# A change to a kernel

A Trainium2 kernel in raw Bass. Each change is traced through the code before it is run; then its result is given, and at the end why.

## The inputs

From the reference program:

~~~python
D_MODEL = 1024
BATCH = 1
SEQ = 512
DEPTH = 1
HG_WIDTH = D_MODEL // 2
HG_HEAD_DIM = 128
HG_HEADS = HG_WIDTH // HG_HEAD_DIM
ML_WIDTH = D_MODEL - HG_WIDTH
ML_V_DIM = 128
ML_HEADS = ML_WIDTH // ML_V_DIM
ML_QK_DIM = ML_V_DIM // 2
D_MIX = HG_WIDTH + ML_WIDTH
CONV_WIDTH = 4
D_FF = 2816
CHUNK = 64
EPS = 1e-6
SPLIT_SIZES = (HG_WIDTH, HG_WIDTH, HG_WIDTH, HG_WIDTH,
               ML_HEADS * ML_QK_DIM, ML_HEADS * ML_QK_DIM,
               ML_WIDTH, ML_WIDTH,
               ML_HEADS, ML_HEADS)
D_IN = 4 * HG_WIDTH + 2 * ML_HEADS * ML_QK_DIM + 2 * ML_WIDTH + 2 * ML_HEADS
DEPTH_2 = 2
MEM_LEN = 256
SGU_BLOCK = 128
A_GROUPS = 4
A_WIDTH = D_MODEL // 2
A_GROUP_DIM = A_WIDTH // A_GROUPS
POOL_WINDOWS = (2, 4, 8, 16)
B_WIDTH = D_MODEL // 2
B_GROUP_DIM = B_WIDTH // len(POOL_WINDOWS)
C_WIDTH = D_MODEL
CONV_K = 3
XATTN_HEADS = 4
XATTN_HEAD_DIM = D_MODEL // XATTN_HEADS
D_FF_2 = ((8 * D_MODEL // 3 + 127) // 128) * 128
FFN_CONV_K = 3
LN_EPS = 1e-5
def setup_inputs(seed=0):
    out = dict(first_inputs(seed))
    for name, value in second_inputs(seed + 1).items():
        if name != "x":
            out[name + "_2"] = value
    return out
def setup_inputs(seed=0):
    import zlib
    import numpy as np
    out = dict(_drawn_inputs(seed))
    spreads = {}
    factors = {'conv_b': 4.13,
     'sgu_ln_g_2': 6.784,
     'sgu_ln_b_2': 24.619,
     'sgu_b_2': 3.022,
     'ffn_conv_b_2': 8.0,
     'pool_scale_2': 3.492}
    for name, (base, spread) in spreads.items():
        noise = np.random.default_rng([zlib.crc32(name.encode()), seed]).standard_normal(out[name].shape)
        drawn = base * np.exp(spread * noise) if base else spread * noise
        out[name] = __import__('jax').numpy.asarray(drawn.astype(out[name].dtype))
    for name, factor in factors.items():
        out[name] = (out[name] * factor).astype(out[name].dtype)
    return out
~~~

## The kernel

This version passes the check below. Parts that the changes do not touch are left out, as marked.

~~~python
import concourse.bass as bass
from concourse import mybir
from contextlib import ExitStack
P = 128
T = 512
D = 1024
KD = D // P
FF = 2816
KF = FF // P
MEM = 256
NT = T // P
HEADS = 4
CHUNK = 128
FULL = 16 * P
LEVELS = (64, 32, 16, 8, 4, 2, 1)
# ... lines 16 to 21 left out
U0, UNITS, IN0, USED0, _u, _in, _used = {}, {}, {}, {}, 0, 0, 0
# ... lines 23 to 35 left out
RMS_SECOND = {n: NT * i for i, n in enumerate(["start", "down0", "mixout"])}
# ... lines 37 to 46 left out
def build(nc, a):
    f32, f32r, u32 = mybir.dt.float32, mybir.dt.float32r, mybir.dt.uint32
    ACT, ALU, AX = mybir.ActivationFunctionType, mybir.AluOpType, mybir.AxisListType
    V, S, G = nc.vector, nc.scalar, nc.gpsimd
    ctx = ExitStack()
    with ctx:
        KB = 1024
# ... lines 54 to 59 left out
        a_hi = at("a_hi", [P, KD, T], f32r, X0 + 16 * KB)
        a_lo = at("a_lo", [P, KD, T], f32r, X0 + 32 * KB)
# ... lines 62 to 70 left out
        eps6, eps5, one, primed, eps24 = (small[:, n:n + 1] for n in range(5))
# ... lines 72 to 76 left out
        def arena(name, shape, dt, kb):
            return at(name, shape, dt, A0 + kb * KB)
# ... lines 79 to 95 left out
        scores = arena("scores", [P, HEADS, T], f32, 24)
        q_fm = arena("q_fm", [P, HEADS, T], f32, 32)
        Gc = arena("Gc", [P, HEADS, T], f32, 40)
        q_dec = arena("q_dec", [P, HEADS, T], f32, 40)
        k_fm = arena("k_fm", [P, HEADS, T], f32, 48)
        sigm = arena("sigm", [P, 2, NT, MEM], f32, 48)
        lev = [arena(f"lev{n}", [P, HEADS, T], f32, kb) for n, kb in enumerate((64, 56, 0))]
# ... lines 103 to 114 left out
        masks = arena("masks", [P, 8, P], u32, 96.0625)
# ... lines 116 to 121 left out
        row_nm = arena("row_nm", [HEADS, T], f32, 102.5)
        sel = arena("sel", [HEADS, HEADS, P], f32, 104.5)
        hgate = arena("hgate", [P, HEADS, T], f32, 24)
# ... lines 125 to 131 stand in the diff
        pool = [arena(f"pool{n}", [P, 4, PAD + T], f32, 16 + 8.5 * n) for n in range(3)]
        ab_rows = arena("ab_rows", [P, 3, T], f32, 42)
        ws_t = arena("ws_t", [P, 4, P], f32, 48)
# ... lines 135 to 141 left out
        yc = arena("yc", [P, KD, T], f32, 8)
# ... lines 143 to 156 left out
        bank = ctx.enter_context(nc.psum_tensor("bank", [P, 8, T], f32))
# ... lines 158 to 162 left out
        gemm_done = sem("gemm_done")
# ... lines 164 to 188 left out
        a_hi_k = sem("a_hi_k")
# ... lines 190 to 197 left out
        conv_done = sem("conv_done")
        h_hi_done = sem("h_hi_done")
        h_done = sem("h_done")
# ... lines 201 to 207 stand in the diff
            mlstm_gate hgrn_input logf_ready cum_decay keys_fm rest_decay q_decay
            chunk_decay level_exp hgrn_square hgrn_rms sgu_v sgu_u sgu_std
            pool_in mem_hi_done c_gate c_conv_start mem_kv attn_q attn_exp
            probs_t c_columns mlstm_arg mlstm_p mlstm_masked mlstm_y lb_diff
            gate_w_lo mconv_done c_row neg_m_row neg_bm_row forget_ready keys_tm
            keys_decayed level_diff level_ready scores_taken states_ready hgrn_y sgu_stats
# ... lines 214 to 216 left out
        def gemm_at(name, u, m=1):
            return 2 * (IN0[name] + u) + m + 1
        def unit_used(g):
# ... lines 220 to 223 left out
            if u == UNITS[name] - 1:
                return y_done, Y0[name] + NT
            return out_used, USED0[name] + u + 1
        def freed(name, u):
# ... lines 228 to 230 left out
            if kind == "mixin":
                if u < 6:
                    return SIG["hgrn_input"], u + 1
                if u < 8:
# ... lines 235 to 241 stand in the diff
                return SIG["mem_kv"], 8 * n + u + 1
            return (SIG["c_product"], u + 1) if u < 8 else (SIG["c_y"], u - 7)
        def place(name, k):
            return (k + HEADS) % KD if name == "about" else k
        def hi_at(name, k=KD - 1):
            return GEN[name] + place(name, k) + 1
        def low_at(name, k):
            return (a_odd if k % 2 else a_even), GEN[name] // 2 + place(name, k) // 2 + 1
        SCORE_AT = {0: (5, 0), 1: (6, 0), 2: (7, 0), 3: (6, 3 * P)}
# ... lines 251 to 256 stand in the diff
            return slice(t * P, (t + 1) * P)
        def pair(b):
# ... lines 259 to 263 left out
        def _(sp):
            def stream(phase, first=0, last=None):
                for u in range(first, UNITS[phase] if last is None else last):
# ... lines 267 to 289 left out
            for n, (dst, src) in enumerate([(wg_raw[:, :, :], a["w_gates"]), (lbt[:, :, :], a["lb_rows"]),
                                            (sel[:, :, :], a["sel"]), (gbias[0:HEADS, :], a["gate_bias"])]):
                sp.dma_start(dst, src).then_inc(mix_in[n], 16)
            sp.dma_start(masks[:, :, :], a["masks"]).then_inc(mask_in, 16)
# ... lines 294 to 303 left out
            for n, (dst, src) in enumerate([(ab_rows[:, :, :], a["ab_rows"]), (ws_t[:, :, :], a["ws_t"]),
                                            (pool_w[:, :, :], a["pool_w"]), (inv_cnt[:, :, :], a["inv_cnt"])]):
                sp.dma_start(dst, src).then_inc(ab_in[n], 16)
# ... lines 307 to 343 left out
        def _(gp):
            def low_odd(gen, src, hi=a_hi, lo=a_lo):
                for k in (5, 7, 1, 3) if gen == "about" else (1, 3, 5, 7):
                    gp.wait_ge(a_hi_k, hi_at(gen, k))
                    G.tensor_tensor(lo[:, k, :], src(k), hi[:, k, :], ALU.subtract).then_inc(a_odd, 1)
            for l, hs in enumerate(LEVELS):
# ... lines 350 to 357 left out
                g, d = blocks(Gc, hs), blocks(lev[l % 3], hs)
                mid = g[:, :, 0, hs - 1:hs].broadcast_to([P, HEADS * T // (2 * hs), hs])
                G.tensor_tensor(d[:, :, 1, :], g[:, :, 1, :], mid, ALU.subtract)
                G.tensor_tensor(d[:, :, 0, :], mid, g[:, :, 0, :], ALU.subtract).then_inc(SIG["level_diff"], 1)
# ... lines 362 to 368 stand in the diff
            low_odd("wo1", lambda k: o32[:, k % 2, :], o_hi, o_lo)
        @block.tensor
        def _(pe):
            mm = nc.tensor.matmul
            PARTS = ((w_hi, a_hi), (w_lo, a_hi), (w_hi, a_lo))
# ... lines 374 to 376 left out
            def feature_tile(name, u, m, cols, b=None):
                s = (U0[name] + u) % SLOTS
                b = 2 * (u % 2) if b is None else b
                for k in range(KD):
                    for j, (w, act_in) in enumerate(PARTS):
                        c0 = (m * KD + k) * P
# ... lines 383 to 385 left out
            def feature_units(name, first, last):
                for u in range(first, last):
                    pe.wait_ge(w_split, U0[name] + u + 1)
                    bank_wait(name, u)
                    for m in range(2):
                        feature_tile(name, u, m, slice(0, T)).then_inc(gemm_done, 1)
            def head_units(name, gen):
# ... lines 393 to 408 left out
                for u in range(2):
                    for m in range(2):
                        feature_tile(name, u, m, late).then_inc(gemm_done, 1)
            def token_tile(name, u, t):
                s, b = (U0[name] + u) % SLOTS, 2 * (u % 2) + t // 2
                c0 = (t % 2) * 256
# ... lines 415 to 426 left out
            def turn(gen, t):
                src = x if gen not in RMS_SECOND else xn
# ... lines 429 to 438 left out
            def rows_part(name, u, t, acts, k_of, first, last):
                s = (U0[name] + u) % SLOTS
                hi, lo = acts
                for r in range(2):
                    k = k_of(u) + r
                    for n in range(2):
                        c0 = r * D + n * T
                        for j, (w, act_in) in enumerate(((w_hi, hi), (w_lo, hi), (w_hi, lo))):
                            done = mm(bank[:, 2 * t + n, :], act_in[:, k, tok(t)], w[:, s, c0:c0 + T],
                                      start=(first and r == 0 and j == 0), stop=(last and r == 1 and j == 2))
                return done
# ... lines 450 to 514 left out
                    token_tile("mixin", u, 2 * m)
                    token_tile("mixin", u, 2 * m + 1).then_inc(gemm_done, 1)
                else:
                    feature_tile("mixin", u, m, slice(0, T)).then_inc(gemm_done, 1)
# ... lines 519 to 537 left out
            def mlstm_scores(h):
# ... lines 539 to 547 left out
                mm(bank[:, 4, :], sel[:, h, :], row_nm[:, :], start=True, stop=True).then_inc(SIG["mlstm_m_mm"], 1)
                for s in (0, 1, 3, 2):
                    if s == 2 and h:
                        pe.wait_ge(SIG["mlstm_y"], h)
                    b, c0 = SCORE_AT[s]
                    mm(bank[:, b, c0:c0 + T - s * P], k[:, s * P:(s + 1) * P], q[:, s * P:T],
                       start=True, stop=True).then_inc(SIG["mlstm_scores_mm"], 1)
            def mlstm_values(h):
# ... lines 556 to 558 left out
                for n in range(NT):
                    c0 = (n % 2) * (P + 1)
# ... lines 561 to 589 left out
            def state_adds():
# ... lines 591 to 593 left out
                for n in range(NT - 1):
                    for h in range(HEADS):
                        last = mm(bank[:, 4 + n, h * P:(h + 1) * P], kdec[:, n, h * P:(h + 1) * P],
                                  v_tm[:, n, h * P:(h + 1) * P], start=True, stop=True)
                last.then_inc(SIG["state_add_mm"], 1)
            def level_scores(l):
# ... lines 600 to 615 stand in the diff
                pe.wait_ge(SIG["q_decayed"], 1)
                for n in range(NT):
                    for h in range(HEADS):
                        c0 = n * P
                        last = mm(bank[:, 4 + n, h * P:(h + 1) * P], scores[:, h, c0:c0 + P],
                                  v_tm[:, n, h * P:(h + 1) * P], start=True, stop=(n == 0))
                        if n:
                            last = mm(bank[:, 4 + n, h * P:(h + 1) * P], q_dec[:, h, c0:c0 + P],
# ... lines 624 to 632 left out
            def mixer():
                pe.wait_ge(a_lo_tok, TURN0["down0"] + 2)
                for u in range(2):
                    pe.wait_ge(w_split, U0["mixin"] + u + 1)
                    token_tile("mixin", u, 0)
                    if u:
                        turn("down0", 3)
                    token_tile("mixin", u, 1)
                    if not u:
                        turn("down0", 2)
                for t in (2, 3):
                    pe.wait_ge(a_lo_tok, TURN0["down0"] + t + 1)
                    for u in range(2):
                        last = token_tile("mixin", u, t)
                        if t == 3:
                            last.then_inc(gemm_done, 2)
# ... lines 649 to 670 left out
                pe.wait_ge(SIG["rows_taken"], 1)
# ... lines 672 to 693 left out
                piece(13, 0)
                mlstm_turn(1)
                mlstm_scores(2)
# ... lines 697 to 703 stand in the diff
                    pe.wait_ge(*low_at("mixout", 2 * u))
                    pe.wait_ge(*low_at("mixout", 2 * u + 1))
                ready(0)
                pe.wait_ge(*freed("mixin", 12))
                pe.wait_ge(*freed("mixin", 13))
# ... lines 709 to 734 left out
            def memory_unit(phase, u):
# ... lines 736 to 742 left out
                for m in range(2):
# ... lines 744 to 752 left out
                    last.then_inc(gemm_done, 1)
# ... lines 754 to 895 left out
        def _(act):
            links = [0]
            split_to = [0]
            def link(ins):
                links[0] += 1
                ins.then_inc(act_link, 1)
                act.wait_ge(act_link, links[0])
            def split_upto(g):
                for u in range(split_to[0], min(g + 1, N_UNITS)):
                    act.wait_ge(w_loaded[u % SLOTS], 16 * (u // SLOTS + 1))
                    S.activation(w_hi[:, u % SLOTS, :], raw[:, u % SLOTS, :], ACT.Copy).then_inc(w_hi_done, 1)
                    split_to[0] = u + 1
            def prime_sqrt():
                S.activation(primed, one, ACT.Sqrt)
            def first_rms(name, t):
                half = name[0] == "d"
                act.wait_ge(y_done, Y0[name] + t + 1)
                link(S.activation(junk[:, :], bank[:, 2 * t:2 * t + 2, :].rearrange("p b c -> p (b c)"), ACT.Square,
                                  accum_out=stat[:, t, 0:1]))
                S.activation(stat[:, t, 0:1], stat[:, t, 0:1], ACT.Sqrt, scale=(4.0 if half else 1.0) / D,
                             bias=eps24 if half else eps6).then_inc(rms_first, 1)
            def second_rms(name, t):
                if name == "start":
                    act.wait_ge(x_in[t], 16)
                else:
                    act.wait_ge(x_res, RMS_FIRST[name] + t + 1)
                link(S.activation(junk[:, :], x[:, t, :], ACT.Square, accum_out=stat[:, t, 2:3]))
                S.activation(stat[:, t, 2:3], stat[:, t, 2:3], ACT.Sqrt, scale=1.0 / D,
                             bias=eps6).then_inc(rms_second, 1)
# ... lines 925 to 927 left out
            def take_turned(gen, t):
                act.wait_ge(turned, TURN0[gen] + t + 1)
                S.activation(a_hi[:, :, tok(t)], pair(turn_bank(gen, t)), ACT.Copy).then_inc(a_hi_tok, 1)
# ... lines 931 to 952 left out
            def rms_out(name, again):
                end = U0[name] + UNITS[name]
                out_begins(name)
                split_upto(end)
                first_rms(name, 0)
                if again:
                    second_rms(name, 0)
                first_rms(name, 1)
                take_turned(name, 0)
                if again:
                    second_rms(name, 1)
                first_rms(name, 2)
                take_turned(name, 1)
                if again:
                    second_rms(name, 2)
                first_rms(name, 3)
                split_upto(end + 1)
                take_turned(name, 2)
                if again:
                    second_rms(name, 3)
                split_upto(end + 2)
                take_turned(name, 3)
            def ln_out(name):
                end = U0[name] + UNITS[name]
# ... lines 977 to 1006 left out
            def mlstm_weights(h):
                for s in range(NT):
                    act.wait_ge(SIG["mlstm_arg"], 4 * h + s + 1)
                    S.activation(mp[:, s * T + s * P:(s + 1) * T], mp[:, s * T + s * P:(s + 1) * T],
                                 ACT.Exp).then_inc(SIG["mlstm_weight"], 1)
# ... lines 1012 to 1028 left out
            S.activation(w_hi[:, 0, 0:FULL // 2], raw[:, 0, 0:FULL // 2], ACT.Copy).then_inc(half_hi, 1)
            take_turned("start", 1)
            act.wait_ge(w_loaded[0], 16)
            S.activation(w_hi[:, 0, FULL // 2:FULL], raw[:, 0, FULL // 2:FULL], ACT.Copy).then_inc(w_hi_done, 1)
# ... lines 1033 to 1041 left out
            mi = U0["mixin"]
            act.wait_ge(SIG["lb_diff"], 1)
            S.activation(lb[:, :, :], lb[:, :, :], ACT.Sigmoid).then_inc(SIG["lb_sigmoid"], 1)
# ... lines 1045 to 1048 left out
            def level_exp(l):
                act.wait_ge(SIG["level_diff"], l + 1)
                S.activation(lev[l % 3][:, :, :], lev[l % 3][:, :, :], ACT.Exp).then_inc(SIG["level_exp"], 1)
            def conv_start(t):
                act.wait_ge(gemm_done, gemm_at("mixin", 6 + t // 2, t % 2))
# ... lines 1054 to 1056 left out
            def conv_silu(t):
                act.wait_ge(SIG["mconv_done"], t + 1)
                S.activation(mqk[:, t, :], mqk[:, t, :], ACT.Silu).then_inc(SIG["mqk_ready"], 1)
            def hgrn_input(u):
                act.wait_ge(gemm_done, gemm_at("mixin", u))
                if u < 2:
                    ins = S.activation(sigm[:, u, :, :], tokens(u), ACT.Sigmoid)
                elif u < 4:
                    ins = S.activation(v_tm[:, :, (u - 2) * 256:(u - 1) * 256], tokens(u), ACT.Copy)
                else:
                    ins = S.activation(q_fm[:, 2 * u - 8:2 * u - 6, :], bank[:, 2 * (u % 2):2 * (u % 2) + 2, :], ACT.Silu)
                ins.then_inc(SIG["hgrn_input"], 1)
            def mlstm_v(j):
                act.wait_ge(gemm_done, gemm_at("mixin", 8 + j))
                S.activation(mv_tm[:, :, 2 * j:2 * j + 2, 0:P],
# ... lines 1072 to 1088 stand in the diff
            act.wait_ge(SIG["forget_ready"], 2)
            S.activation(logf[:, :, :], logf[:, :, :], ACT.Ln).then_inc(SIG["logf_ready"], 1)
            split_upto(mi + 4)
            hgrn_input(2)
            split_upto(mi + 5)
            act.wait_ge(mix_in[0], 16)
            S.activation(wg_hi[:, :, :], wg_raw[:, :, :], ACT.Copy).then_inc(SIG["gate_w_hi"], 1)
            act.wait_ge(SIG["cum_decay_mm"], 1)
            S.activation(Gc[:, :, :], bank[:, 4:8, :], ACT.Copy).then_inc(SIG["cum_decay"], 1)
            act.wait_ge(SIG["cum_decay"], 1)
            S.activation(g_end[:, :], Gc[:, :, :].rearrange("p h (n c) -> p (h n) c", c=CHUNK)[:, :, CHUNK - 1],
                         ACT.Exp).then_inc(SIG["chunk_decay"], 1)
# ... lines 1101 to 1103 left out
            split_upto(mi + 7)
            act.wait_ge(SIG["rest_decay_mm"], 1)
            S.activation(rest_exp[:, :, :], bank[:, 4:8, :], ACT.Exp).then_inc(SIG["rest_decay"], 1)
            level_exp(1)
            hgrn_input(4)
            act.wait_ge(SIG["keys_transposed"], 1)
            S.activation(k_fm[:, :, :], bank[:, 4:8, :], ACT.Copy).then_inc(SIG["keys_fm"], 1)
            split_upto(mi + 8)
            hgrn_input(5)
            level_exp(2)
# ... lines 1114 to 1143 stand in the diff
            prime_sqrt()
            for n in range(NT):
                act.wait_ge(SIG["hgrn_out_mm"], n + 1)
# ... lines 1147 to 1149 left out
            split_upto(mi + 13)
            mlstm_gate(0)
            act.wait_ge(SIG["hgrn_turned"], 1)
            for h in range(HEADS):
# ... lines 1154 to 1186 stand in the diff
            split_upto(ab + 3)
            for u in (0, 1):
                act.wait_ge(gemm_done, gemm_at("ab", u))
                S.activation(pool[0][:, 2 * u:2 * u + 2, PAD:PAD + T], bank[:, 2 * u:2 * u + 2, :],
                             ACT.Copy).then_inc(SIG["pool_in"], 1)
            for u in (2, 3):
                split_upto(ab + u + 2)
                b = 2 * (u % 2)
                act.wait_ge(gemm_done, gemm_at("ab", u))
# ... lines 1196 to 1202 left out
            S.activation(mem_hi[:, :, :], mem_raw[:, :, :], ACT.Copy).then_inc(SIG["mem_hi_done"], 1)
            for u in (4, 5):
                split_upto(ab + u + 2)
                act.wait_ge(gemm_done, gemm_at("ab", u))
                S.activation(ug[:, 2 * (u - 4):2 * (u - 4) + 2, :], bank[:, 2 * (u % 2):2 * (u % 2) + 2, :],
                             ACT.Gelu_apprx_tanh).then_inc(SIG["sgu_u"], 1)
            for k in (4, 5, 6, 7, 0, 1, 2, 3):
                act.wait_ge(*((SIG["ab_ya"], k + 1) if k < 4 else (SIG["ab_yb"], k - 3)))
                src = ug[:, k, :] if k < 4 else pool[1][:, k - 4, PAD:PAD + T]
                S.activation(a_hi[:, k, :], src, ACT.Copy).then_inc(a_hi_k, 1)
            for layer in range(2):
                if layer == 1:
                    ci, cw = U0["cin"], VCOL["c_conv_w_2"]
                    for u in range(12):
# ... lines 1217 to 1221 left out
                        if u < 8:
                            b = 2 * (u % 2)
                            act.wait_ge(gemm_done, gemm_at("cin", u, 0))
                            if u >= 2:
                                act.wait_ge(SIG["c_product"], u - 2 + 1)
                            S.activation(cc[:, u % 2, :], bank[:, b, :], ACT.Copy).then_inc(SIG["c_gate"], 1)
                        if u == 9:
                            act.wait_ge(mem_in, 32)
                            S.activation(mem_hi[:, :, :], mem_raw[:, :, :], ACT.Copy).then_inc(SIG["mem_hi_done"], 1)
                        if u >= 8:
                            act.wait_ge(SIG["c_y"], u - 7)
                            for k in (2 * u - 16, 2 * u - 15):
                                S.activation(y_hi[:, k, :], yc[:, k, :], ACT.Copy).then_inc(a_hi_k, 1)
                end = ("about", "cout")[layer]
# ... lines 1236 to 1301 left out
        def _(dve):
            links = [0]
            split_to = [0]
            def link(ins):
                links[0] += 1
                ins.then_inc(dve_link, 1)
                dve.wait_ge(dve_link, links[0])
            def split_upto(g):
                for u in range(split_to[0], min(g + 1, N_UNITS)):
                    dve.wait_ge(w_hi_done, u + 1)
                    V.tensor_tensor(w_lo[:, u % SLOTS, :], raw[:, u % SLOTS, :], w_hi[:, u % SLOTS, :],
                                    ALU.subtract).then_inc(w_split, 1)
                    split_to[0] = u + 1
            def wide(t):
                return bank[:, 2 * t:2 * t + 2, :].rearrange("p b c -> p (b c)")
            def rows_ready(stage):
                dve.wait_ge(rows_in, 16 * (ROWS.index(stage) + 1))
            def add_rms(name, t):
                dve.wait_ge(rms_first, RMS_FIRST[name] + t + 1)
                link(V.reciprocal(stat[:, t, 1:2], stat[:, t, 0:1]))
                V.scalar_tensor_tensor(res[:, t % 2, :], wide(t), stat[:, t, 1:2], rows_ab[:, 0, :],
                                       ALU.mult, ALU.mult).then_inc(y_taken, 1)
                dve.wait_ge(y_taken, Y0[name] + t + 1)
                V.tensor_tensor(x[:, t, :], x[:, t, :], res[:, t % 2, :],
                                ALU.add).then_inc(x_res if name != "down1" else x_tok, 1)
            def norm_rms(name, t):
                dve.wait_ge(rms_second, RMS_SECOND[name] + t + 1)
                link(V.reciprocal(stat[:, t, 3:4], stat[:, t, 2:3]))
                if t >= 2:
                    dve.wait_ge(turned, TURN0[name] + t - 1)
                V.scalar_tensor_tensor(xn[:, t % 2, :], x[:, t, :], stat[:, t, 3:4],
                                       wide(3) if name == "start" else rows_ab[:, 1, :],
                                       ALU.mult, ALU.mult).then_inc(x_tok, 1)
# ... lines 1335 to 1349 left out
            def low_turned(gen, t):
                dve.wait_ge(a_hi_tok, TURN0[gen] + t + 1)
                V.tensor_tensor(a_lo[:, :, tok(t)], pair(turn_bank(gen, t)), a_hi[:, :, tok(t)],
                                ALU.subtract).then_inc(a_lo_tok, 1)
            def up(f):
# ... lines 1355 to 1357 left out
                for n in range(KF):
                    s, b = n % 2, 2 * (n % 2)
                    if conv:
                        c0 = 2 * (F0[f] - F0[2] + n)
# ... lines 1362 to 1374 left out
            def rms_out(name, again):
                end = U0[name] + UNITS[name]
                split_upto(end)
                rows_ready(name)
                add_rms(name, 0)
                if again:
                    norm_rms(name, 0)
                add_rms(name, 1)
                low_turned(name, 0)
                if again:
                    norm_rms(name, 1)
                add_rms(name, 2)
                low_turned(name, 1)
                if again:
                    norm_rms(name, 2)
                add_rms(name, 3)
                split_upto(end + 1)
                low_turned(name, 2)
                if again:
                    norm_rms(name, 3)
                split_upto(end + 2)
                low_turned(name, 3)
            def ln_out(name):
                end = U0[name] + UNITS[name]
# ... lines 1399 to 1425 left out
            def low_parts(gen, srcs, ks, hi=a_hi, lo=a_lo):
                for k in ks:
                    dve.wait_ge(a_hi_k, hi_at(gen, k))
                    V.tensor_tensor(lo[:, k, :], srcs(k), hi[:, k, :], ALU.subtract).then_inc(a_even, 1)
# ... lines 1430 to 1436 left out
            def mlstm_probs(h):
                for i, s in enumerate((0, 1, 3, 2)):
                    b, c0 = SCORE_AT[s]
# ... lines 1440 to 1448 left out
            def mlstm_scale(h):
# ... lines 1450 to 1457 left out
                link(V.tensor_tensor(mcol[:, 1, :], den, den, ALU.mult))
# ... lines 1459 to 1461 left out
                link(V.reciprocal(scale, mcol[:, 1, :]))
                link(V.tensor_tensor(scale, scale, den, ALU.mult))
                if h:
                    dve.wait_ge(SIG["mlstm_turned"], h)
                V.tensor_tensor(mtmp[:, :].rearrange("p (b n v) -> p b n v", b=2, n=2), halves(5)[:, :, :, 0:P],
                                scale.rearrange("p (b n) -> p b n", b=2).unsqueeze(3).broadcast_to([P, 2, 2, P]),
# ... lines 1468 to 1473 stand in the diff
            V.memset(ones[:, :], 1.0)
            V.memset(eps6, 1e-6)
            V.memset(eps5, 1e-5)
            V.memset(eps24, 4e-6)
            V.memset(one, 1.0).then_inc(consts_v, 1)
            dve.wait_ge(gain_mm, 1)
            norm_rms("start", 0)
            norm_rms("start", 1)
            low_turned("start", 0)
# ... lines 1483 to 1499 left out
            mi = U0["mixin"]
# ... lines 1501 to 1523 left out
            def conv_taps(t):
                dve.wait_ge(SIG["mconv_start"], t + 1)
                for tap in (1, 2, 3):
                    ins = V.scalar_tensor_tensor(mqk[:, t, tap:T], bank[:, t, 0:T - tap],
                                                 vec[:, cw + 4 * (3 - tap) + t:cw + 4 * (3 - tap) + t + 1],
                                                 mqk[:, t, tap:T], ALU.mult, ALU.add)
                    if tap < 3:
                        link(ins)
                    else:
                        ins.then_inc(SIG["mconv_done"], 1)
            def level_mul(l):
                hs = LEVELS[l]
                d = blocks(lev[l % 3], hs)
                dve.wait_ge(SIG["level_exp"], l + 1)
                V.tensor_tensor(d[:, :, 1, :], d[:, :, 1, :], blocks(q_fm, hs)[:, :, 1, :], ALU.mult)
                V.tensor_tensor(d[:, :, 0, :], d[:, :, 0, :], blocks(k_fm, hs)[:, :, 0, :], ALU.mult).then_inc(SIG["level_ready"], 1)
            def take_scores(l):
# ... lines 1541 to 1551 stand in the diff
            for n in (1, 2):
                for h in range(HEADS):
                    ins = V.scalar_tensor_tensor(states[:, n, h, :], states[:, n - 1, h, :],
                                                 g_end[:, h * NT + n:h * NT + n + 1],
                                                 bank[:, 4 + n, h * P:(h + 1) * P], ALU.mult, ALU.add)
                    if h == HEADS - 1 and n == 1:
                        link(ins)
            ins.then_inc(SIG["states_ready"], 1)
            split_upto(mi + 8)
# ... lines 1561 to 1597 left out
            for n in range(NT):
                dve.wait_ge(SIG["hgrn_square"], n + 1)
                ins = V.tensor_reduce(hcol[:, n, :], squares[:, n, :].rearrange("p (h v) -> p h v", h=HEADS), AX.X, ALU.add)
            ins.then_inc(SIG["hgrn_ms"], 1)
# ... lines 1602 to 1611 left out
            split_upto(mi + 13)
            dve.wait_ge(SIG["c_columns"], 1)
            def hgrn_gated(h):
                dve.wait_ge(SIG["hgate_in"], h // 2 + 1)
                dve.wait_ge(SIG["hgrn_taken"], h + 1)
                V.tensor_tensor(hgate[:, h, :], yh[:, h, :], hgate[:, h, :], ALU.mult).then_inc(SIG["hgrn_y"], 1)
            mlstm_args(0)
# ... lines 1619 to 1625 stand in the diff
            hgrn_gated(0)
            hgrn_gated(1)
            split_upto(mi + 15)
            mlstm_scale(1)
# ... lines 1630 to 1650 stand in the diff
            split_upto(ab + 3)
            for n in range(3):
                ins = V.memset(pool[n][:, :, 0:PAD], 0.0)
            link(ins)
# ... lines 1655 to 1657 left out
            for g in range(4):
                src = pool[0]
                for n in range(g + 1):
# ... lines 1661 to 1663 left out
                    src = dst
# ... lines 1665 to 1678 left out
            for t in range(NT):
                ins = V.tensor_scalar(gv[:, t, :], gv[:, t, :], mv4[:, t, 0:1], rs4[:, t:t + 1], ALU.subtract, ALU.mult)
# ... lines 1681 to 1689 left out
            for g in range(4):
                dve.wait_ge(SIG["pool_mm"], g + 1)
                c0 = VCOL["pool_scale_2"] + g
# ... lines 1693 to 1703 left out
            for layer in range(2):
                if layer == 1:
                    ci, cw = U0["cin"], VCOL["c_conv_w_2"]
                    for u in range(12):
                        split_upto(ci + u + 2)
                        b = 2 * (u % 2)
                        if u < 8:
# ... lines 1711 to 1716 left out
                            for tap in (1, 2):
                                c0 = cw + 8 * (2 - tap) + u
# ... lines 1719 to 1730 left out
                end = ("about", "cout")[layer]
# ... lines 1732 to 1790 left out
def kernel(**inputs):
# ... lines 1792 to 1794 left out
    def tiles(w, order):
        n = w.shape[1] // P
        w = w.reshape(KD, P, n, P).transpose(2, 1, 0, 3)[np.asarray(order)]
        return w.reshape(len(order) // 2, 2, P, KD * P).transpose(0, 2, 1, 3).reshape(-1, P, FULL)
    def columns(w, first, n):
        w = w[:, first:first + 256 * n]
        return w.reshape(KD, P, n, 256).transpose(2, 1, 0, 3).reshape(n, P, FULL)
# ... lines 1802 to 1805 left out
    def both(first, second):
        return [t for j in range(KF) for t in (first + j, second + j)]
    i = inputs
    mix, ab, cin = i["w_mix_in"][0], i["ab_w_in_2"][0], i["c_w_in_2"][0]
# ... lines 1810 to 1817 stand in the diff
    for layer in range(2):
        wkv = i["xa_wkv_2"][layer]
        if layer:
            full += [tiles(cin, [t for j in range(8) for t in (8 + j, 16 + j)] + list(range(8))),
                     weight_rows(i["c_w_out_2"][0])]
        full += [tiles(wkv[:, :D], range(KD)), columns(wkv, D, 4), tiles(i["xa_wq_2"][layer], range(KD)),
                 weight_rows(i["xa_wo_2"][layer]), tiles(i["ffn_w_up_2"][layer], both(KF, 0)),
# ... lines 1825 to 1829 left out
    masks = [s == t] + [(s // (2 * h) == t // (2 * h)) & (s // h % 2 == 0) & (t // h % 2 == 1) for h in LEVELS]
# ... lines 1831 to 1866 left out
~~~

## The check

Each version is built for the chip and then run in the instruction-level simulator with its race detector on. The run must end, and the outputs must be finite and agree with the reference within bounds. A version can fail by a data race, a semaphore race, a deadlock, NaN or inf, wrong values, a read of memory that it has not written, or a refusal by the build. The simulator fills memory that was never written with NaN and refuses most reads of bytes that still belong to an earlier tile.

## Change 1, to the kernel above

~~~diff
--- before.py
+++ after.py
@@ -125,7 +125,9 @@
         yh = arena("yh", [P, HEADS, T], f32, 32)
         mgate = arena("mgate", [P, HEADS, T], f32, 48)
         mp = arena("mp", [P, NT * (T + P)], f32, 0)
-        msq = arena("msq", [P, T], f32, 40)
+        msq = arena("msq", [P, T], f32, 16)
+        m_hi = arena("m_hi", [P, KD, T], f32r, 56)
+        m_lo = arena("m_lo", [P, KD, T], f32r, 32)
         gv = arena("gv", [P, NT, T], f32, 0)
         ug = arena("ug", [P, 4, T], f32, 8)
         PAD = 16
@@ -201,7 +203,7 @@
         dve_link = sem("dve_link")
         act_link = sem("act_link")
         SIG = {n: sem(n) for n in """gate_rows_mm c_columns_mm mlstm_m_mm mlstm_scores_mm mlstm_num_mm mlstm_den cum_decay_mm
-            rows_taken hgrn_taken hgate_in q_decayed
+            rows_taken hgrn_taken hgate_in q_decayed mgate_raw
             keys_transposed rest_decay_mm state_add_mm level_scores_mm hgrn_out_mm attn_scores_mm probs_transposed
             attn_out_mm spatial_mm pool_mm mlstm_weight mlstm_square mlstm_rms gate_w_hi
             lb_sigmoid mconv_start mqk_ready f_row_log mlstm_v exp_neg_m
@@ -235,7 +237,9 @@
                     return SIG["mconv_done"], 2 * u - 10
                 if u < 10:
                     return SIG["mlstm_v"], u - 7
-                return (SIG["mlstm_gate"], u - 9) if u < 12 else (SIG["hgate_in"], u - 11)
+                if u == 10:
+                    return SIG["mlstm_gate"], 1
+                return (SIG["hgate_in"], u - 10) if u < 13 else (SIG["mgate_raw"], 1)
             if kind == "ab":
                 return (SIG["pool_in"], SIG["sgu_v"], SIG["sgu_u"])[u // 2], u % 2 + 1
             if kind == "kv":
@@ -251,6 +255,9 @@
         F0 = {f: KF * f for f in range(4)}
         def halves(b):
             return bank[:, b:b + 2, 0:2 * (P + 1)].rearrange("p b (n c) -> p b n c", c=P + 1)
+        def level_bank(l):
+            b = 4 + 2 * (l % 2)
+            return bank[:, b:b + 2, :].rearrange("p b (n c) -> p (b n) c", c=P // 2)
         def blocks(t, hs):
             return t[:, :, :].rearrange("p h (n two c) -> p (h n) two c", two=2, c=hs)
         def tok(t):
@@ -362,7 +369,7 @@
             gp.wait_ge(SIG["q_decay"], 1)
             gp.wait_ge(SIG["hgrn_input"], 6)
             G.tensor_tensor(q_dec[:, :, :], q_dec[:, :, :], q_fm[:, :, :], ALU.mult).then_inc(SIG["q_decayed"], 1)
-            low_odd("mixout", lambda k: hgate[:, k, :] if k < HEADS else mgate[:, k - HEADS, :])
+            low_odd("mixout", lambda k: hgate[:, k, :] if k < HEADS else mgate[:, k - HEADS, :], m_hi, m_lo)
             low_odd("about", lambda k: ug[:, k, :] if k < 4 else pool[1][:, k - 4, PAD:PAD + T])
             low_odd("wo0", lambda k: o32[:, k % 2, :], o_hi, o_lo)
             low_odd("cout", lambda k: yc[:, k, :], y_hi, y_lo)
@@ -600,16 +607,18 @@
                 if l == 0:
                     pe.wait_ge(SIG["hgrn_input"], 6)
                     pe.wait_ge(SIG["states_ready"], 1)
+                    for h in range(HEADS):
+                        for n in range(NT):
+                            last = mm(bank[:, 4 + h, tok(n)], k_fm[:, h, tok(n)], q_fm[:, h, tok(n)],
+                                      start=True, stop=True)
                 else:
                     pe.wait_ge(SIG["level_ready"], l)
-                    pe.wait_ge(SIG["scores_taken"], l)
-                for h in range(HEADS):
-                    for n in range(NT):
-                        c0 = n * P
-                        lhs = k_fm if l == 0 else lev[(l - 1) % 3]
-                        rhs = q_fm if l == 0 else lev[(l - 1) % 3]
-                        last = mm(bank[:, 4 + h, c0:c0 + P], lhs[:, h, c0:c0 + P],
-                                  rhs[:, h, c0:c0 + P], start=True, stop=True)
+                    pe.wait_ge(SIG["scores_taken"], max(l - 1, 1))
+                    for h in range(HEADS):
+                        for n in range(NT):
+                            both = lev[(l - 1) % 3][:, h, tok(n)]
+                            later = both.rearrange("p (b two c) -> p b two c", two=2, c=LEVELS[l - 1])[:, :, 1, :]
+                            last = mm(level_bank(l)[:, h * NT + n, :], both, later, start=True, stop=True)
                 last.then_inc(SIG["level_scores_mm"], 1)
             def hgrn_out():
                 pe.wait_ge(SIG["scores_taken"], len(LEVELS) + 1)
@@ -697,7 +706,7 @@
                 piece(13, 1)
                 mlstm_values(2)
                 def part(u, t):
-                    return rows_part("mixout", u, t, (a_hi, a_lo), lambda u: 2 * u, u == 0, u == 3)
+                    return rows_part("mixout", u, t, (m_hi, m_lo), lambda u: 2 * u, u == 0, u == 3)
                 def ready(u):
                     pe.wait_ge(w_split, U0["mixout"] + u + 1)
                     pe.wait_ge(a_hi_k, hi_at("mixout", 2 * u + 1))
@@ -1072,17 +1081,26 @@
                              bank[:, 2 * j:2 * j + 2, :].rearrange("p b (t h c) -> p (b t) h c", t=2, h=2),
                              ACT.Copy).then_inc(SIG["mlstm_v"], 1)
             def mlstm_gate(j):
-                act.wait_ge(gemm_done, gemm_at("mixin", 10 + j))
-                S.activation(mgate[:, 2 * j:2 * j + 2, :], bank[:, 2 * j:2 * j + 2, :],
-                             ACT.Sigmoid).then_inc(SIG["mlstm_gate"], 1)
+                if j == 0:
+                    act.wait_ge(gemm_done, gemm_at("mixin", 10))
+                    src = bank[:, 0:2, :]
+                else:
+                    act.wait_ge(SIG["mgate_raw"], 1)
+                    src = mgate[:, 2:4, :]
+                S.activation(mgate[:, 2 * j:2 * j + 2, :], src, ACT.Sigmoid).then_inc(SIG["mlstm_gate"], 1)
+            def mlstm_gate_raw():
+                act.wait_ge(gemm_done, gemm_at("mixin", 13))
+                S.activation(mgate[:, 2:4, :], bank[:, 2:4, :], ACT.Copy).then_inc(SIG["mgate_raw"], 1)
             def hgrn_gate(j):
-                act.wait_ge(gemm_done, gemm_at("mixin", 12 + j))
-                S.activation(hgate[:, 2 * j:2 * j + 2, :], bank[:, 2 * j:2 * j + 2, :],
-                             ACT.Silu).then_inc(SIG["hgate_in"], 1)
+                act.wait_ge(gemm_done, gemm_at("mixin", 11 + j))
+                b = 2 - 2 * j
+                S.activation(hgate[:, 2 * j:2 * j + 2, :], bank[:, b:b + 2, :], ACT.Silu).then_inc(SIG["hgate_in"], 1)
+            def prime_exp():
+                link(S.activation(primed, one, ACT.Exp))
             def out_high(k):
                 act.wait_ge(*((SIG["hgrn_y"], k + 1) if k < HEADS else (SIG["mlstm_y"], k - HEADS + 1)))
                 src = hgate[:, k, :] if k < HEADS else mgate[:, k - HEADS, :]
-                S.activation(a_hi[:, k, :], src, ACT.Copy).then_inc(a_hi_k, 1)
+                S.activation(m_hi[:, k, :], src, ACT.Copy).then_inc(a_hi_k, 1)
             hgrn_input(0)
             hgrn_input(1)
             act.wait_ge(SIG["keys_tm"], 1)
@@ -1114,30 +1132,30 @@
             split_upto(mi + 9)
             conv_start(0)
             conv_start(1)
-            conv_silu(0)
             split_upto(mi + 10)
             level_exp(3)
+            conv_silu(0)
+            conv_silu(1)
             conv_start(2)
-            conv_silu(1)
             level_exp(4)
+            split_upto(mi + 11)
             conv_start(3)
-            conv_silu(2)
-            split_upto(mi + 11)
+            level_exp(5)
             act.wait_ge(mix_in[3], 16)
             act.wait_ge(SIG["gate_rows_mm"], 1)
             link(S.activation(row_i[:, :], bank[0:HEADS, 0, :], ACT.Identity, bias=gbias[0:HEADS, 0:1]))
             S.activation(row_b[:, :], bank[32:32 + HEADS, 0, :], ACT.Identity,
                          bias=gbias[0:HEADS, 1:2]).then_inc(SIG["rows_taken"], 1)
-            level_exp(5)
+            conv_silu(2)
             conv_silu(3)
             act.wait_ge(SIG["rows_taken"], 1)
             link(S.activation(row_t[:, :], row_b[:, :], ACT.Abs))
             link(S.activation(row_t[:, :], row_t[:, :], ACT.Exp, scale=-1.0))
             S.activation(row_t[:, :], row_t[:, :], ACT.Ln, bias=one[0:HEADS, :]).then_inc(SIG["f_row_log"], 1)
+            split_upto(mi + 12)
             level_exp(6)
             S.activation(q_dec[:, :, :], Gc[:, :, :], ACT.Exp).then_inc(SIG["q_decay"], 1)
             mlstm_v(0)
-            split_upto(mi + 12)
             act.wait_ge(SIG["neg_bm_row"], 1)
             S.activation(row_em[:, :], row_em[:, :], ACT.Exp).then_inc(SIG["exp_neg_m"], 1)
             mlstm_v(1)
@@ -1154,33 +1172,56 @@
                 S.activation(yh[:, h, :], bank[:, 4 + h, :], ACT.Copy,
                              scale=vec[:, VCOL["hgrn_norm"] + h:VCOL["hgrn_norm"] + h + 1]).then_inc(SIG["hgrn_taken"], 1)
             mlstm_weights(0)
-            mlstm_gate(1)
+            prime_sqrt()
             split_upto(mi + 14)
             mlstm_squares(0)
             mlstm_root(0)
+            hgrn_gate(0)
+            prime_exp()
             mlstm_weights(1)
-            hgrn_gate(0)
+            prime_sqrt()
             split_upto(mi + 15)
             mlstm_squares(1)
             mlstm_root(1)
-            mlstm_weights(2)
             hgrn_gate(1)
+            prime_exp()
             out_high(0)
             out_high(1)
+            mlstm_weights(2)
+            prime_sqrt()
             split_upto(mi + 16)
             out_high(2)
             out_high(3)
+            mlstm_gate_raw()
             mlstm_squares(2)
             mlstm_root(2)
+            mlstm_gate(1)
+            prime_exp()
             mlstm_weights(3)
-            split_upto(mi + 17)
+            prime_sqrt()
             out_high(4)
             out_high(5)
+            split_upto(mi + 17)
             mlstm_squares(3)
             mlstm_root(3)
             out_high(6)
             out_high(7)
-            rms_out("mixout", True)
+            end = mi + UNITS["mixin"] + UNITS["mixout"]
+            first_rms("mixout", 0)
+            first_rms("mixout", 1)
+            second_rms("mixout", 0)
+            split_upto(end)
+            second_rms("mixout", 1)
+            first_rms("mixout", 2)
+            take_turned("mixout", 0)
+            take_turned("mixout", 1)
+            second_rms("mixout", 2)
+            first_rms("mixout", 3)
+            split_upto(end + 1)
+            take_turned("mixout", 2)
+            second_rms("mixout", 3)
+            split_upto(end + 2)
+            take_turned("mixout", 3)
             up(1)
             rms_out("down1", False)
             ab = U0["ab"]
@@ -1468,6 +1509,7 @@
                                 ALU.mult).then_inc(SIG["mlstm_scaled"], 1)
             def mlstm_gated(h):
                 dve.wait_ge(SIG["mlstm_turned"], h + 1)
+                dve.wait_ge(SIG["mlstm_gate"], h // 2 + 1)
                 c0 = VCOL["mlstm_norm"] + h
                 V.scalar_tensor_tensor(mgate[:, h, :], bank[:, 7, :], vec[:, c0:c0 + 1], mgate[:, h, :],
                                        ALU.mult, ALU.mult).then_inc(SIG["mlstm_y"], 1)
@@ -1541,11 +1583,18 @@
                 dve.wait_ge(SIG["level_scores_mm"], l + 1)
                 if l:
                     dve.wait_ge(SIG["scores_taken"], l)
-                b = 4
-                V.copy_predicated(scores[:, :, :].rearrange("p h (n c) -> p (h n) c", c=P),
-                                  masks[:, l:l + 1, :].broadcast_to([P, HEADS * NT, P]),
-                                  bank[:, b:b + 4, :].rearrange("p h (n c) -> p (h n) c", c=P)
-                                  ).then_inc(SIG["scores_taken"], 1)
+                if l == 0:
+                    ins = V.copy_predicated(scores[:, :, :].rearrange("p h (n c) -> p (h n) c", c=P),
+                                            masks[:, l:l + 1, :].broadcast_to([P, HEADS * NT, P]),
+                                            bank[:, 4:8, :].rearrange("p h (n c) -> p (h n) c", c=P))
+                else:
+                    hs = LEVELS[l - 1]
+                    later = masks[:, l, :].rearrange("p (b two c) -> p b two c", two=2, c=hs)[:, :, 1, :]
+                    ins = V.copy_predicated(
+                        scores[:, :, :].rearrange("p h (n b two c) -> p (h n) b two c", b=P // (2 * hs), two=2, c=hs)[:, :, :, 1, :],
+                        later.unsqueeze(1).broadcast_to([P, HEADS * NT, P // (2 * hs), hs]),
+                        level_bank(l).rearrange("p n (b c) -> p n b c", c=hs))
+                ins.then_inc(SIG["scores_taken"], 1)
             dve.wait_ge(SIG["state_add_mm"], 1)
             link(V.tensor_copy(states[:, 0, :, :], bank[:, 4, :].rearrange("p (h v) -> p h v", h=HEADS)))
             dve.wait_ge(SIG["chunk_decay"], 1)
@@ -1619,7 +1668,6 @@
             mlstm_probs(0)
             split_upto(mi + 14)
             mlstm_scale(0)
-            dve.wait_ge(SIG["mlstm_gate"], 2)
             mlstm_gated(0)
             mlstm_args(1)
             mlstm_probs(1)
@@ -1630,21 +1678,37 @@
             mlstm_gated(1)
             mlstm_args(2)
             mlstm_probs(2)
-            low_parts("mixout", lambda k: hgate[:, k, :], (0,))
+            low_parts("mixout", lambda k: hgate[:, k, :], (0,), m_hi, m_lo)
             hgrn_gated(2)
             hgrn_gated(3)
             split_upto(mi + 16)
-            low_parts("mixout", lambda k: hgate[:, k, :], (2,))
+            low_parts("mixout", lambda k: hgate[:, k, :], (2,), m_hi, m_lo)
             mlstm_scale(2)
             mlstm_gated(2)
             mlstm_args(3)
             mlstm_probs(3)
+            low_parts("mixout", lambda k: mgate[:, k - HEADS, :], (4,), m_hi, m_lo)
             split_upto(mi + 17)
-            low_parts("mixout", lambda k: mgate[:, k - HEADS, :], (4,))
             mlstm_scale(3)
             mlstm_gated(3)
-            low_parts("mixout", lambda k: mgate[:, k - HEADS, :], (6,))
-            rms_out("mixout", True)
+            low_parts("mixout", lambda k: mgate[:, k - HEADS, :], (6,), m_hi, m_lo)
+            end = mi + UNITS["mixin"] + UNITS["mixout"]
+            rows_ready("mixout")
+            add_rms("mixout", 0)
+            add_rms("mixout", 1)
+            norm_rms("mixout", 0)
+            split_upto(end)
+            norm_rms("mixout", 1)
+            low_turned("mixout", 0)
+            add_rms("mixout", 2)
+            low_turned("mixout", 1)
+            norm_rms("mixout", 2)
+            add_rms("mixout", 3)
+            split_upto(end + 1)
+            low_turned("mixout", 2)
+            norm_rms("mixout", 3)
+            split_upto(end + 2)
+            low_turned("mixout", 3)
             up(1)
             rms_out("down1", False)
             ab = U0["ab"]
@@ -1810,8 +1874,8 @@
     late = (2, 3, 0, 1)
     full = [tiles(i["ffn1_w_in"][0], both(0, KF)), weight_rows(i["ffn1_w_out"][0]),
             columns(mix, 512, 2), columns(mix, 1024, 2), tiles(mix[:, :3584], [0, 1, 2, 3]),
-            tiles(mix[:, :3584], [16, 17, 18, 19]), columns(mix, 2560, 2), tiles(mix[:, :3584], [24, 25, 26, 27]),
-            tiles(mix[:, :3584], [12, 13, 14, 15]),
+            tiles(mix[:, :3584], [16, 17, 18, 19]), columns(mix, 2560, 2),
+            tiles(mix[:, :3584], [24, 25, 12, 13, 14, 15, 26, 27]),
             weight_rows(i["w_mix_out"][0]),
             tiles(i["ffn2_w_in"][0], both(0, KF)), weight_rows(i["ffn2_w_out"][0]),
             tiles(ab, [8, 9, 10, 11]), columns(ab, 512, 2), tiles(ab, [0, 1, 2, 3]), weight_rows(i["ab_w_out_2"][0], late)]
~~~

### Trace

1. Inventory, in diff order.
- Arena: `msq` moves from 40 to 16 KB. New `m_hi` covers 56 to 72 KB and new `m_lo` covers 32 to 48 KB.
- `SIG` gains `mgate_raw`.
- `freed` changes for mixin units 11 to 13. `level_bank` is new (banks 4-5 or 6-7, as [P,16,64]).
- gpsimd `low_odd("mixout")` uses `m_hi`, `m_lo`.
- PE `level_scores` streams only 64 later columns for l>=1 and waits for `scores_taken` at `max(l - 1, 1)`. `rows_part` for mixout reads `m_hi`, `m_lo`.
- ACT: gates re-indexed, `mlstm_gate_raw` and `prime_exp` added, convolution and level exponentials reordered, mixout tail written out.
- DVE: wait moved into `mlstm_gated`, `take_scores` changed, mixout tail written out.
- Host: column tiles reordered.

2. Do weights and consumers agree? `tiles` makes a unit of two entries, so [24,25,12,13,14,15,26,27] gives unit 10 = 24,25 (mlstm gate 0), 11 = 12,13, 12 = 14,15 (hgrn gates), 13 = 26,27 (mlstm gate 1). Banks are `2 * (u % 2)`: unit 11 in 2-3, 12 in 0-1, 13 in 2-3. `hgrn_gate(0)` waits for `gemm_at("mixin", 11)` with b=2; `hgrn_gate(1)` waits for 12 with b=0. `mlstm_gate_raw` waits for 13 and reads `bank[:, 2:4, :]`. All match.

3. `freed`: u=10 gives `mlstm_gate` 1, u=11 `hgate_in` 1, u=12 `hgate_in` 2, u=13 `mgate_raw` 1. Each is the increment of the ACT read of that bank. PE waits on `freed("mixin", 12)` and 13 before mixout parts reach banks 0-3, so no bank conflict arises there.

4. Level banks. l=1 writes 6-7 after `scores_taken` 1, which empties all of level 0. l=2 writes 4-5 after 1: those banks last held level 0. l=3 writes 6-7 after 2, so level 1 is taken. l=7 writes 6-7 after 6, so level 5 is taken. PE writes one pair while DVE reads the other; the Trainium skill's collision rule is per bank and quadrant, so it holds. `hgrn_out` still waits for 8. Every matmul is a closed `start=True, stop=True` group, so cleared bits in a shared bank cost nothing.

5. Level values. l=1, hs=64: `later` is columns 64..127 of the block, [P,1,64]. l=7, hs=1: [P,64,1], stride 2. Output is 128 rows by 64 columns, exactly 16*64 = 1024 floats in two banks, and no matmul crosses a bank. DVE destination is [P,16,b,hs] over the `two`=1 half; the mask is `masks[:, l, :]` with the same split, and PSUM order (b c) is the same. The host mask requires `t // h % 2 == 1`, so the skipped half was never selected. Three free dimensions per operand match the pattern of the `mtmp` multiply with [P,2,2,P]. Only one tensor input is in PSUM. Legal.

6. Does `m_lo` run over `yh`, both from 32 KB? Slice k is at 32+2k, as `yh[h]` is at 32+2h. `m_lo[0]` is written after `hi_at("mixout", 0)`, which follows `hgrn_y` 1, the increment of the reader of `yh[0]`. For k=1 and 3 gpsimd waits for the high part, behind `hgrn_y` 2 and 4. k=2 follows `hgrn_y` 3. k=4..7 lie on old `q_dec`, last read by `hgrn_out`. Closed.

7. `m_hi` at 56-72 lies on `lev[1]` and `lev[0]`. `out_high(0)` comes behind `hgrn_y` 1, behind `hgrn_taken`, behind the output matmuls, which wait for all scores. Other tensors in 8-24, 56-72 and at `mtmp` are declared in unseen lines; `msq` at 16 cannot be fully closed.

8. `ab_rows` at 42 and `ws_t` at 48 are DMA targets, and `m_lo` now lives until mixout's matmuls finish. The waits of those DMAs are left out. They belong to the ab phase, after a second feed-forward that stands between mixout and ab, and they follow the weight stream, whose slots wait on use. No early write is shown.

9. Gate chain. `mlstm_gate_raw` writes `mgate[:, 2:4]`; `mlstm_gate(1)` waits for `mgate_raw` 1 and works in place. `mlstm_gated(h)` waits for `mlstm_gate` h//2+1: 1,1,2,2. That replaces the removed wait fully. ACT issues gate(1) after root(2), which needs `mlstm_values(2)`; PE issues that after `piece(13, 1)`. No circle: `mlstm_scores(2)` needs `mlstm_y` 2, and heads 0 and 1 need only gate 1.

10. Unit 13 waits for `hgate_in` 1, now after root(0). `piece(13, 0)` stands just before `mlstm_turn(1)`, so head 0's values should precede it; the exact lines are unseen. `out_high(0)` and `(1)` now precede `mlstm_weights(2)`: DVE runs `hgrn_gated(0)`, `(1)` before `mlstm_scale(1)`, so they need no later weight. `low_parts` (4) moved before DVE `split_upto(mi + 17)`; ACT runs `out_high(4)` before its own split 17. No circle.

11. ACT reorder: `level_exp(5)` now precedes `rows_taken`. It needs `level_diff` 6, hence a free `lev[2]`, hence level-3 scores on PE. If PE put those after its wait for `rows_taken`, the kernel would hang. Similarly `split_upto(mi + 12)` precedes `level_exp(6)`. PE and DVE order there is left out and the diff leaves it alone, so this remains an open risk. `conv_silu(1)` before `conv_start(2)` needs only tap 1.

12. Mixout tail. ACT: first 0, 1, second 0, split, second 1, first 2, turned 0. DVE: add 0, 1, norm 0, split, norm 1, low 0, add 2. `second_rms(0)` waits for add 0, `norm_rms(1)` for second 1, `low_turned(0)` for turned 0, `add_rms(2)` for first 2: each producer is earlier on its own queue. `first_rms(2)` needs only y of t=2. `norm_rms(2)` waits for one turn. `a_hi` and `a_lo` are no longer read by mixout, so early turned writes harm nothing. The call `out_begins(name)` is dropped; its body is unseen. Sqrt was primed before root(3), and table state does not affect values.

13. Added `prime_sqrt` and `prime_exp` write the same scratch column on one engine, the latter with `link`; nobody reads it.

14. Weighing: no printed line shows a fault. The riskiest new access is `m_lo` over `yh`, closed by `act.wait_ge(*((SIG["hgrn_y"], k + 1) ...` before each high part. What remains is a hang through the earlier `level_exp(5)`, or an unseen arena overlap. The forecast is a pass.

Verdict before the run: it passes the check (chance of passing: 77 in 100).

### Result

The version passed the check. It also gave the right result on a Trainium2 chip.

## Why change 1 passed

A near version failed with a data race:

~~~text
RaceCondition: Single-core race (core 0)
WRITE(a_hi_50) without proper synchronization with prior op READ(a_hi_50) which is PE instruction #2974, but this WRITE is only synchronized with PE instructions through #2972.
Prior Instruction I-3795 :  PE Matmult out=[dt.float32@bank_set+1024:[[4096, 128], [1, 512]]] in=[dt.float32r@a_hi_50_set:[[4096, 128], [1, 512]], dt.float32r@w_lo_53_set+4096:[[8192, 128], [1, 128]]] start_tensor_calc=False stop_tensor_calc=False tile_size=(128, 128) tile_position=(0, 0) 
[cut]
~~~

From that version to this one:

~~~diff
--- before.py
+++ after.py
@@ -1101,5 +1101,5 @@
                 act.wait_ge(*((SIG["hgrn_y"], k + 1) if k < HEADS else (SIG["mlstm_y"], k - HEADS + 1)))
                 src = hgate[:, k, :] if k < HEADS else mgate[:, k - HEADS, :]
-                S.activation(a_hi[:, k, :], src, ACT.Copy).then_inc(a_hi_k, 1)
+                S.activation(m_hi[:, k, :], src, ACT.Copy).then_inc(a_hi_k, 1)
             hgrn_input(0)
             hgrn_input(1)
~~~

The easiest place to break is `out_high(0)`. In the kernel before the change it followed `hgrn_gate(1)`, which waited on `gemm_at("mixin", 13)`, so the last mixin unit had finished reading `a_hi`. Now `hgrn_gate(1)` waits only for unit 12, and `mlstm_gate_raw()`, which waits for unit 13, comes after `out_high(3)`. Unit 13 may therefore still be reading `a_hi` when the mixout high parts are written. The line `S.activation(m_hi[:, k, :], src, ACT.Copy)` keeps this right by writing a separate buffer. `rows_part` and both low-part paths use `m_hi` and `m_lo`.

The near version differs only in writing `a_hi[:, k, :]` there. Its message names a matmul that reads 512 columns of `a_hi` at offset 0, with `w_lo` at offset 4096 and output at bank offset 1024. That is a feature tile with m=0 and k=0 in bank 2, which fits an odd unit. With four slots of 2048 elements the weights lie in slot 2, and counting 22 plus 11 units before mixin puts unit 13 there. The writer is likely `out_high(0)`; the message does not print its instruction.

The deciding rule comes from the message: a write must be ordered after the prior PE read of the same bytes.

The trace in hindsight. The forecast was right. Steps 6, 7 and 10 came nearest: they clear the new buffers' overlap with `yh` and the levels, and see that `out_high(0)` moved earlier. None asks what that move does to unit 13's reads of `a_hi`, the reason the separate buffer is needed. Step 12 discusses `a_hi` only for the later turned writes. Steps 7, 8, 10, 11 and 12 rested partly on left-out lines: arena neighbours, DMA waits, PE order around `piece(13, 0)` and `rows_taken`, and `out_begins`. The pass settles the hang doubt of step 11 and shows no harmful overlap in the checked run; the chip run also gave the right result.

To carry over. When a producer is moved ahead of the wait that showed an earlier phase had finished reading its buffer, check that another wait still shows this before it writes, or that it writes another buffer and every consumer reads that one; in the second case check also who last used the new buffer's bytes.
